# A change to a kernel

A Trainium2 kernel in raw Bass. Each change is traced through the code before it is run; then its result is given, and at the end why.

## The inputs

From the reference program:

~~~python
D_MODEL = 1024
BATCH = 1
SEQ = 4096
DEPTH = 1
DEC_BATCH = 8
DEC_SEQ = 16
PAST_LEN = 1024
CHUNK = 64
PLE_DIM = 256
H_A = 8
DK = 64
DV = 64
W_A = H_A * DV
QKV_A = 2 * H_A * DK + H_A * DV
CONV_W = 4
H_B = 8
D_B = 64
W_B = H_B * D_B
LEFT_CHUNKS = 8
BAND_PAST = LEFT_CHUNKS * CHUNK
MAX_REL = 128
N_REL = 2 * MAX_REL + 1
D_MIX = W_A + W_B
SPLIT_SIZES = (QKV_A, H_A, H_A, W_A, W_B, W_B, W_B, W_B)
D_PROJ = sum(SPLIT_SIZES)
EPS = 1e-6
kernel_name = 'hybrid_gdn_chunkband_streaming_step'
_drawn_inputs = setup_inputs
def setup_inputs(seed: int = 0) -> dict:
    key = jax.random.key(seed)
    ks = jax.random.split(key, 24)
    f32 = jnp.float32
    def nrm(k, shape, s):
        return jax.random.normal(k, shape, f32) * s
    wc = min(BAND_PAST, PAST_LEN)
    dt = jnp.exp(jax.random.uniform(ks[12], (DEPTH, H_A), f32, math.log(1e-3), math.log(1e-1)))
    return {
        'x_prompt': nrm(ks[0], (BATCH, SEQ, D_MODEL), 1.0),
        'x_sample': nrm(ks[1], (DEC_BATCH, DEC_SEQ, D_MODEL), 1.0),
        'state_conv': nrm(ks[2], (DEPTH, DEC_BATCH, CONV_W - 1, QKV_A), 1.0),
        'state_gdn': nrm(ks[3], (DEPTH, DEC_BATCH, H_A, DK, DV), 0.3),
        'cache_k': nrm(ks[4], (DEPTH, DEC_BATCH, wc, H_B, D_B), 1.0),
        'cache_v': nrm(ks[5], (DEPTH, DEC_BATCH, wc, H_B, D_B), 1.0),
        'p_prompt': nrm(ks[6], (DEPTH, BATCH, SEQ, PLE_DIM), 1.0),
        'p_sample': nrm(ks[7], (DEPTH, DEC_BATCH, DEC_SEQ, PLE_DIM), 1.0),
        'ln_g': 1.0 + nrm(ks[8], (DEPTH, D_MODEL), 0.05),
        'w_in': nrm(ks[9], (DEPTH, D_MODEL, D_PROJ), D_MODEL ** -0.5),
        'conv_w': nrm(ks[10], (DEPTH, CONV_W, QKV_A), CONV_W ** -0.5),
        'a_log': jnp.log(jax.random.uniform(ks[11], (DEPTH, H_A), f32, 1.0, 16.0)),
        'dt_bias': dt + jnp.log(-jnp.expm1(-dt)),
        'gdn_norm_g': 1.0 + nrm(ks[13], (DEPTH, DV), 0.05),
        'q_norm_g': 1.0 + nrm(ks[14], (DEPTH, D_B), 0.05),
        'k_norm_g': 1.0 + nrm(ks[15], (DEPTH, D_B), 0.05),
        'rel_bias': nrm(ks[16], (DEPTH, H_B, N_REL), 0.5),
        'w_out': nrm(ks[17], (DEPTH, D_MIX, D_MODEL), D_MIX ** -0.5),
        'w_ple_proj': nrm(ks[18], (DEPTH, PLE_DIM, D_MODEL), PLE_DIM ** -0.5),
        'ple_norm_g': 1.0 + nrm(ks[19], (DEPTH, D_MODEL), 0.05),
        'w_ple_gate': nrm(ks[20], (DEPTH, D_MODEL, D_MODEL), D_MODEL ** -0.5),
    }
def setup_inputs(seed=0):
    import zlib
    import numpy as np
    out = dict(_drawn_inputs(seed))
    spreads = {}
    factors = {'cache_k': 2.782,
     'gdn_norm_g': 3.034,
     'q_norm_g': 8.0,
     'rel_bias': 5.279,
     'ple_norm_g': 3.501}
    for name, (base, spread) in spreads.items():
        noise = np.random.default_rng([zlib.crc32(name.encode()), seed]).standard_normal(out[name].shape)
        drawn = base * np.exp(spread * noise) if base else spread * noise
        out[name] = jnp.asarray(drawn.astype(out[name].dtype))
    for name, factor in factors.items():
        out[name] = (out[name] * factor).astype(out[name].dtype)
    return out
~~~

## The kernel

This version passes the check below. Parts that the changes do not touch are left out, as marked.

~~~python
from contextlib import ExitStack
import concourse.bass as bass
import numpy as np
from concourse import mybir
F32 = mybir.dt.float32
F32R = mybir.dt.float32r
ACT = mybir.ActivationFunctionType
ALU = mybir.AluOpType
AX = mybir.AxisListType
P = 128
EPS = 1e-6
class Phase:
# ... lines 13 to 15 left out
    def sb(self, name, shape, dt=F32):
        return self.stack.enter_context(self.nc.sbuf_tensor(name, shape, dt))
    def ps(self, name, shape, dt=F32):
        return self.stack.enter_context(self.nc.psum_tensor(name, shape, dt))
    def sem(self, name):
        self.sems.append(self.nc.alloc_semaphore(name=name))
        return self.sems[-1]
# ... lines 23 to 28 left out
    for sem, value in regs:
# ... lines 30 to 39 left out
def matmul3(nc, out, x_hi, x_lo, w_hi, w_lo, first, last):
    nc.tensor.matmul(out, x_hi, w_hi, start=first, stop=False)
    nc.tensor.matmul(out, x_hi, w_lo, start=False, stop=False)
    return nc.tensor.matmul(out, x_lo, w_hi, start=False, stop=last)
# ... lines 44 to 47 left out
def weight_hi(e, k, stages, hi, there, hi_ok):
    e.wait_ge(there[k], 16)
    e.activation(hi[k], stages[k % len(stages)], ACT.Copy).then_inc(hi_ok, 1)
def weight_lo(v, k, stages, hi, lo, hi_ok, lo_ok):
    v.wait_ge(hi_ok, k + 1)
    v.tensor_tensor(lo[k], stages[k % len(stages)], hi[k].bitcast(F32), ALU.subtract).then_inc(lo_ok, 1)
def project_a(nc, d, s):
    D, KT, QKV = s.D, s.D // P, s.QKV
    TILES = s.SEQ // P + 1
    BLOCKS = s.SEQ // (2 * P)
# ... lines 58 to 79 stand in the diff
        kq = [ph.sb(f"a_kq{i}", [P, 512]) for i in range(2)]
        qsq = ph.sb("a_qsq", [P, PAIRS, N])
# ... lines 82 to 87 stand in the diff
        var = ph.sb("a_var", [P, 2])
        rstd = ph.sb("a_rstd", [P, 2])
        neg_half = ph.sb("a_neg_half", [P, 2])
        dt_b = ph.sb("a_dt", [2 * HA, 1])
        alog = ph.sb("a_alog", [2 * HA, 1])
# ... lines 93 to 106 stand in the diff
        rated = ph.sem("a_rated")
        w_in = [ph.sem(f"a_w_in{i}") for i in range(SLOTS)]
# ... lines 109 to 117 left out
        full_ok = ph.sem("a_full_ok")
        hi_ok = ph.sem("a_hi_ok")
        lo_ok = ph.sem("a_lo_ok")
        grp_ok = ph.sem("a_grp_ok")
        evac = ph.sem("a_evac")
        halo_in = ph.sem("a_halo_in")
        halo_ok = ph.sem("a_halo_ok")
        conv = ph.sem("a_conv")
        silu = ph.sem("a_silu")
        kq_ps = ph.sem("a_kq_ps")
        kq_ok = ph.sem("a_kq_ok")
        kq_out = [ph.sem(f"a_kq_out{i}") for i in range(2)]
        qsq_ok = ph.sem("a_qsq_ok")
        rows_ps = ph.sem("a_rows_ps")
        rows_ok = ph.sem("a_rows_ok")
        rows_out = ph.sem("a_rows_out")
        ab_ok = ph.sem("a_ab_ok")
        ab_v = ph.sem("a_ab_v")
        ab_s = ph.sem("a_ab_s")
        spilled = [ph.sem(f"a_spilled{i}") for i in range(2)]
# ... lines 138 to 147 stand in the diff
                eng.wait_ge(w_lo_g, upto // 2)
        def lo_part(eng, m, done):
            k, a, b = PIECES[m]
            eng.wait_ge(w_hi_ok, m + 1)
            eng.tensor_tensor(w_lo[:, k, a:b], stage[m % SLOTS][:, 0:b - a], w_hi[:, k, a:b].bitcast(F32),
                              ALU.subtract).then_inc(done, 1)
        block = stack.enter_context(nc.Block())
        @block.sync
        def _(sp):
# ... lines 157 to 167 stand in the diff
                e = f % 2
                for c2 in range(2):
                    there = d.kq[4 * b + f // 2 * 2 + c2, e * PAIRS:(e + 1) * PAIRS]
                    sp.dma_start(there.rearrange("a x j i -> j (a x) i"),
                                 kq[e][c2 * C:(c2 + 1) * C, :].rearrange("j (a i) -> j a i", a=2 * PAIRS)).then_inc(kq_out[e], 16)
            def store_rows(b):
                sp.wait_ge(rows_ok, b + 1)
                for p in range(PAIRS):
                    sp.dma_start(d.ssqT[p::PAIRS, b * N:(b + 1) * N], ssq_rows[32 * p:32 * p + 2, :])\
                        .then_inc(rows_out, 16)
# ... lines 178 to 189 stand in the diff
            load_x(1)
            for m, (k, a, b) in enumerate(PIECES):
# ... lines 192 to 197 stand in the diff
                            sp.dma_start(taps[:, j, :], d.conv_w[j, :].rearrange("(g p) -> p g", p=P)).then_inc(consts, 16)
                        sp.wait_ge(cleared, 2)
                        sp.dma_start(dt_b[0:HA, :], d.dt_bias.rearrange("(h o) -> h o", o=1)).then_inc(consts, 16)
                        sp.dma_start(alog[0:HA, :], d.a_log.rearrange("(h o) -> h o", o=1)).then_inc(consts, 16)
                if m == 16:
                    load_x(2)
                    spill(0)
# ... lines 205 to 239 stand in the diff
            pool.memset(neg_half[:, :], -0.5).then_inc(filled, 1)
            pool.memset(pair_ones[:, :], 0.0).then_inc(filled, 1)
# ... lines 242 to 247 left out
            def norm(t):
                a = t % 2
                pool.wait_ge(ssq_ok, t + 1)
                pool.tensor_scalar(var[:, a:a + 1], ssq[:, a:a + 1], 1.0 / D, EPS, ALU.mult, ALU.add).then_inc(var_ok, 1)
                pool.wait_ge(var_ok, t + 1)
                pool.tensor_tensor(rstd[:, a:a + 1], var[:, a:a + 1], neg_half[:, a:a + 1], ALU.pow).then_inc(rstd_ok, 1)
            def halos(b, g):
                n = G * b + g
                x = raw[n % RING]
                if n >= RING:
                    pool.wait_ge(conv, TAPS * (n - RING + 1))
                if b:
                    pool.wait_ge(halo_ok, n - G + 1)
                pool.tensor_copy(x[:, 0:HALO], halo[:, g, :]).then_inc(halo_in, 1)
                pool.wait_ge(halo_in, n + 1)
                pool.wait_ge(evac, n + 1)
                pool.tensor_copy(halo[:, g, :], x[:, N:]).then_inc(halo_ok, 1)
            def query_squares(b):
                x = act[b % 2][:, 0:PAIRS, :]
                pool.wait_ge(silu, G * b + PAIRS)
                if b:
                    pool.wait_ge(rows_ps, b)
                pool.tensor_tensor(qsq[:, :, :], x, x, ALU.mult).then_inc(qsq_ok, 1)
            norm(0)
            norm(1)
            for i in range(HALVES // 2):
                lo_part(pool, 2 * i + 1, w_lo_g)
            for b in range(BLOCKS):
                ahead = list(tiles_of(b + 1))
                for g in range(G):
# ... lines 278 to 287 stand in the diff
        def _(e):
            def square(t):
                e.wait_ge(x_in[t % 2], 16 * (t // 2 + 1))
                if t:
                    e.wait_ge(ssq_ok, t)
                e.activation(squares[:, :], x_raw[t % 2][:, :], ACT.Square, accum_out=ssq[:, t % 2:t % 2 + 1]).then_inc(ssq_ok, 1)
            def scale(t):
# ... lines 295 to 306 stand in the diff
                e.activation(w_hi[:, k, a:b], stage[m % SLOTS][:, 0:b - a], ACT.Copy).then_inc(w_hi_ok, 1)
            def conv_silu(b, g):
                e.wait_ge(conv, TAPS * (G * b + g + 1))
                e.activation(act[b % 2][:, g, :], act[b % 2][:, g, :], ACT.Silu).then_inc(silu, 1)
            def take_kq(b, f):
                n = 4 * b + f
                e.wait_ge(kq_ps, n + 1)
                if n >= 2:
                    e.wait_ge(kq_out[f % 2], 32 * (n // 2))
                e.activation(kq[f % 2][:, :], psK[:, :], ACT.Copy).then_inc(kq_ok, 1)
            def take_rows(b):
                e.wait_ge(rows_ps, b + 1)
                if b:
                    e.wait_ge(rows_out, 16 * PAIRS * b)
                e.activation(ssq_rows[:, :], psAB[:, N:], ACT.Copy).then_inc(rows_ok, 1)
            square(0)
            square(1)
            scale(0)
            hi_part(0)
            hi_part(1)
            scale(1)
            for m in range(2, HALVES):
                hi_part(m)
                if m == 4:
                    split_hi(0)
                if m == 8:
# ... lines 333 to 362 stand in the diff
                            square(ahead[0])
                        if g == 1:
                            scale(ahead[0])
                        if g == 4:
                            split_hi(ahead[0])
                    if len(ahead) > 1:
                        if g == 5:
                            square(ahead[1])
                        if g == 6:
# ... lines 372 to 384 stand in the diff
            def transposes(t):
                pe.wait_ge(scaled, t + 1)
                if t:
                    pe.wait_ge(full_ok, t)
                for k in range(KT):
                    last = nc.tensor.transpose(psT[:, k * P:(k + 1) * P], x_raw[t % 2][:, k * P:(k + 1) * P], ident[:, :])
                last.then_inc(xT_ps, 1)
            def product(out, cols, b, n, first):
                for k in range(KT):
                    if first is not None:
                        weights_ready(pe, first + k + 1)
# ... lines 396 to 401 stand in the diff
                pe.wait_ge(silu, G * b + 2 * PAIRS)
                if n:
                    pe.wait_ge(kq_ok, n)
                rows_e = slice(f % 2 * C, (f % 2 + 1) * C)
                for p in range(PAIRS):
                    for c2 in range(2):
                        at = slice(a * P + c2 * C, a * P + (c2 + 1) * C)
                        last = nc.tensor.matmul(psK[c2 * C:(c2 + 1) * C, p * 2 * C:(p + 1) * 2 * C], x[rows_e, PAIRS + p, at],
                                                x[rows_e, p:p + PAIRS + 1:PAIRS, at], start=True, stop=True)
# ... lines 411 to 442 stand in the diff
            v.memset(alog[:, :], 0.0).then_inc(cleared, 1)
            v.memset(gate[:, :], 1.0).then_inc(cleared, 1)
            v.memset(gate_s[:, :], 1.0).then_inc(cleared, 1)
            v.wait_ge(cleared, 4)
            v.memset(gate[:, 0:N:C], 0.0).then_inc(cleared, 1)
            v.memset(gate_s[:, 0:N:s.DECT], 0.0).then_inc(cleared, 1)
            v.wait_ge(cleared, 6)
            v.wait_ge(ln_in, 16)
            def full(t):
                v.wait_ge(xT_ps, t + 1)
# ... lines 453 to 464 stand in the diff
                x = raw[n % RING]
                v.wait_ge(evac, n + 1)
                v.wait_ge(halo_in, n + 1)
                if b >= 2 and g == 0:
                    v.wait_ge(stored[b % 2], 16 * (b // 2))
                    v.wait_ge(kq_ps, 4 * (b - 1))
                    v.wait_ge(qsq_ok, b - 1)
                out = act[b % 2][:, g, :]
                done = TAPS * n
                v.tensor_scalar(out, x[:, 0:N], taps[:, 0, g:g + 1], None, ALU.mult).then_inc(conv, 1)
# ... lines 475 to 507 stand in the diff
                    full(0)
                if i == 3:
                    split_lo(0)
                if i == 4:
                    full(1)
                if i == 5:
                    split_lo(1)
            v.wait_ge(consts, 16 * (TAPS + 2))
            v.wait_ge(rated, 1)
            for b in range(BLOCKS):
                ahead = list(tiles_of(b + 1))
                if b == 1:
                    v.wait_ge(w_lo_g, HALVES)
                for g in range(G):
# ... lines 522 to 537 stand in the diff
QKS = 3
def column_parts(j, first, last):
    cuts = (first, COLS_A, last) if first == 0 else (first, last)
    return [(a, min(b, j)) for a, b in zip(cuts, cuts[1:]) if a < j]
def solve_plan(units, own, budget):
    C = 64
    HALF = C // 2
    def row_cost(j, first, last, per, fixed):
        return sum(2 * ((c1 - c0) * (C - 1 - j) * per + fixed) for c0, c1 in column_parts(j, first, last))
    def column_cost(j):
        return row_cost(j, 0, HALF, 1 / 960, 0.17) + (0.7 if j == 1 or j % COPIED == 0 else 0.0)
    v, g, e, sp = [], [], [], []
# ... lines 550 to 561 left out
    for n in range(GROUPS):
# ... lines 563 to 571 left out
        for m in range(8):
            sp += [("sqk", n, m)]
            ahead = 8 * n + m - 1 + QKS
# ... lines 575 to 612 left out
    when, at, left = {}, {k: 0 for k in lists}, {k: 0.0 for k in lists}
    for u in range(-own, units + 200):
        late = u >= units
        for k, todo in lists.items():
            left[k] = 1e9 if late else min(left[k], 0.0) + budget(k, u)
            own_steps = {y for y, _ in todo}
            while at[k] < len(todo) and left[k] > 0:
                step, cost = todo[at[k]]
# ... lines 621 to 630 left out
def project_b(nc, d, s):
    D, KT = s.D, s.D // P
    TILES = s.SEQ // P + 1
# ... lines 634 to 637 left out
    C, HA = s.DV, s.HA
    CHUNKS = (TILES - 1) * P // C
    CC = CHUNKS // GROUPS
    LEAD, XBUFS, BANKS, STAGES, PRE, FILL, LAG = 2, 2, 5, 2, 4, 6, 3
# ... lines 642 to 666 left out
    with ExitStack() as stack:
        ph = Phase(nc, stack)
        w_hi = [ph.sb(f"b_w_hi{i}", [P, KT, W], F32R) for i in range(3)]
        w_lo = [ph.sb(f"b_w_lo{i}", [P, KT, W], F32R) for i in range(3)]
        stage = [ph.sb(f"b_stage{i}", [P, W]) for i in range(STAGES)]
        x_full = [ph.sb(f"b_x_full{i}", [P, KT, P]) for i in range(2)]
        xT_hi = [ph.sb(f"b_xT_hi{i}", [P, KT, P], F32R) for i in range(XBUFS)]
        xT_lo = [ph.sb(f"b_xT_lo{i}", [P, KT, P], F32R) for i in range(XBUFS)]
        ROWS = 3
# ... lines 676 to 688 left out
        decays = ph.sb("b_decays", [P, 2, C])
# ... lines 690 to 699 left out
        w_in = [ph.sem(f"b_w_in{i}") for i in range(STAGES)]
# ... lines 701 to 703 left out
        hi_ok = ph.sem("b_hi_ok")
# ... lines 705 to 713 left out
        stored = [ph.sem(f"b_stored{i}") for i in range(ROWS)]
# ... lines 715 to 739 left out
        def out_free(eng, u):
            if u >= ROWS:
                eng.wait_ge(stored[u % ROWS], 16 * (u // ROWS))
# ... lines 743 to 752 left out
        def recurrence(eng, counter, tmp, n, j, first, last, made, col=None):
            N, U = matrices(n)
# ... lines 755 to 757 left out
            if col is not None:
                if j == 1 or j % COPIED == 0:
                    block = slice(j // COPIED * COPIED, (j // COPIED + 1) * COPIED)
                    eng.tensor_copy(col[:, :, :], N[:, :, block].rearrange("p i j -> p j i")).then_inc(counter, 1)
# ... lines 762 to 775 left out
            for x, (c0, c1) in enumerate(parts):
                eng.wait_ge(counter, made["mult", x])
                eng.tensor_tensor(U[:, c0:c1, j + 1:], U[:, c0:c1, j + 1:], views[x], ALU.add).then_inc(counter, 1)
# ... lines 779 to 784 left out
        def _(sp):
            def load_x(n):
                if n >= 2:
                    sp.wait_ge(lo_ok, n - 1)
                sp.dma_start(x_full[n % 2][:, :, :], d.xT[visits[n][0]]).then_inc(x_in[n % 2], 16)
            def load_w(seg, k):
# ... lines 791 to 793 left out
                there, ok, count = staged(seg, k)
                at = FIRST + seg * W
                sp.dma_start(there, d.w_in[k * P:(k + 1) * P, at:at + W]).then_inc(ok, 16)
            def store(u):
                n, seg = units[u]
                if u in gains:
                    sp.wait_ge(gained, gains.index(u) + 1)
                elif u < HEADS:
                    sp.wait_ge(normed, u + 1)
                else:
                    sp.wait_ge(taken, u - HEADS + 1)
                t = visits[n][0]
                sp.dma_start(d.rows_b[t * P:(t + 1) * P, seg * W:(seg + 1) * W], rows[u % ROWS][:, :])\
                    .then_inc(stored[u % ROWS], 16)
            def solve(u):
                for step in plan["sp"].get(u, ()):
                    kind, n, m = (step + (0, 0))[:3]
# ... lines 811 to 841 left out
                    else:
                        sp.wait_ge(v_beta, n + 1)
                        sp.wait_ge(g_beta, 2 * (n + 1))
                        U = matrices(n)[1]
# ... lines 846 to 878 left out
        def _(pool):
# ... lines 880 to 884 left out
            def solve(u):
                for step in plan["g"].get(u, ()):
                    kind, n, x = (step + (0, 0))[:3]
                    N, U = matrices(n)
# ... lines 889 to 940 left out
        def _(e):
            def weight(seg, k):
                there, ok, count = staged(seg, k)
# ... lines 944 to 947 left out
            def split_hi(n):
                e.wait_ge(x_in[n % 2], 16 * (n // 2 + 1))
                if n >= XBUFS:
                    e.wait_ge(prod, ends[n - XBUFS] + 1)
                e.activation(xT_hi[n % XBUFS][:, :, :], x_full[n % 2][:, :, :], ACT.Copy).then_inc(hi_ok, 1)
            def solve(u):
                for step in plan["e"].get(u, ()):
                    kind, n, x = (step + (0, 0))[:3]
# ... lines 956 to 966 left out
                    else:
                        N, U = matrices(n)
# ... lines 969 to 1022 left out
        def _(v):
# ... lines 1024 to 1028 left out
            def split_lo(n):
                v.wait_ge(hi_ok, n + 1)
                v.tensor_tensor(xT_lo[n % XBUFS][:, :, :], x_full[n % 2][:, :, :], xT_hi[n % XBUFS][:, :, :].bitcast(F32),
                                ALU.subtract).then_inc(lo_ok, 1)
            def solve(u):
                for step in plan["v"].get(u, ()):
                    kind, n, x = (step + (0, 0))[:3]
                    N, U = matrices(n)
# ... lines 1037 to 1112 left out
    G, TAPS, HALO = s.QKV // P, s.CONVW, s.CONVW - 1
# ... lines 1114 to 1117 left out
        ph = Phase(nc, stack)
        xs = ph.sb("c_xs", [P, G, NS, HALO + TS])
        fresh = ph.sb("c_fresh", [P, G, P])
        last = ph.sb("c_last", [P, G, HALO])
# ... lines 1122 to 1135 left out
        conv = ph.sem("c_conv")
        silu = ph.sem("c_silu")
        rows_ps = ph.sem("c_rows_ps")
        rows_ok = ph.sem("c_rows_ok")
        stored = ph.sem("c_stored")
# ... lines 1141 to 1210 left out
    def next(self):
        return self.plus(1)
# ... lines 1213 to 1220 left out
    ok = j <= i
# ... lines 1222 to 1228 left out
    H, C = s.HA, s.DV
# ... lines 1230 to 1235 left out
        ph = Phase(nc, stack)
# ... lines 1237 to 1254 left out
        S = some("S", [P, PAIRS, C], 2)
# ... lines 1256 to 1305 left out
        stored = [ph.sem(f"d_stored{i}") for i in range(2)]
# ... lines 1307 to 1341 left out
            def store(t):
                sp.wait_ge(g_out, t + 1)
                sp.dma_start(d.mixed[t * P:(t + 1) * P, 0:W], out[t % 2][:, :]).then_inc(stored[t % 2], 16)
# ... lines 1345 to 1594 left out
    H, C = s.HA, s.DV
# ... lines 1596 to 1615 left out
        ph = Phase(nc, stack)
# ... lines 1617 to 1631 left out
        KT, QT, KS, QS = (ph.sb(f"e_{k}", [P, PAIRS, P]) for k in ("KT", "QT", "KS", "QS"))
# ... lines 1633 to 1636 left out
        S = ph.sb("e_S", [P, PAIRS, NS, P])
# ... lines 1638 to 1648 left out
        stored = ph.sem("e_stored")
# ... lines 1650 to 1721 left out
            def transposes(bank, src):
                for p in range(PAIRS):
                    last = nc.tensor.transpose(ps[bank][:, p * P:(p + 1) * P], src(p), ident[:, :])
                last.then_inc(t_ok, 1)
# ... lines 1726 to 1911 left out
    H, N = s.HB, s.NREL
    with ExitStack() as stack:
        ph = Phase(nc, stack)
        ext = ph.sb("r_ext", [H, s.EXT])
        loaded, filled, stored = ph.sem("r_loaded"), ph.sem("r_filled"), ph.sem("r_stored")
# ... lines 1917 to 1932 left out
def attend(nc, d, s):
    NT = s.SEQ // P
    H, C = s.HB, s.DB
    PAIRS, W = H // 2, H * C
    BACK = s.BAND // P
    KEYS = s.BAND + P
# ... lines 1939 to 1943 left out
        ph = Phase(nc, stack)
        KT = ph.sb("f_KT", [P, PAIRS, s.SEQ])
# ... lines 1946 to 1950 left out
        neg = [ph.sb(f"f_neg{i}", [P, KEYS]) for i in range(2)]
# ... lines 1952 to 1988 left out
        stored = [ph.sem(f"f_stored{i}") for i in range(2)]
# ... lines 1990 to 2022 left out
            def store(a):
                sp.wait_ge(out_ok, a.t + 1)
                sp.dma_start(d.mixed[slice(a.t * P, (a.t + 1) * P), W:2 * W], out[a.b][:, :]).then_inc(stored[a.b], 16)
# ... lines 2026 to 2259 left out
def attend_sample(nc, d, s):
    NS, TS = s.DECB, s.DECT
    H, C = s.HB, s.DB
    PAIRS, W = H // 2, H * C
    KT, KEYS = s.BAND // P, s.BAND + TS
# ... lines 2265 to 2269 left out
        ph = Phase(nc, stack)
# ... lines 2271 to 2284 left out
        neg, prob = ph.sb("g_neg", [P, KEYS]), ph.sb("g_prob", [P, KEYS])
# ... lines 2286 to 2288 left out
        own = ph.sb("g_own", [P, H])
# ... lines 2290 to 2309 left out
        stored = ph.sem("g_stored")
# ... lines 2311 to 2510 left out
def combine(nc, d, s):
    D, KT = s.D, s.D // P
# ... lines 2513 to 2515 left out
    TILES = s.SEQ // P + 1
    BANK = 512
    HALVES = D // BANK
    WEIGHTS = PT + MT + KT
# ... lines 2520 to 2522 left out
        ph = Phase(nc, stack)
        w_hi = ph.sb("h_w_hi", [P, WEIGHTS, D], F32R)
        w_lo = ph.sb("h_w_lo", [P, WEIGHTS, D], F32R)
# ... lines 2526 to 2545 left out
        psG = ph.ps("h_psG", [P, D])
        consts = ph.sem("h_consts")
        filled = ph.sem("h_filled")
        w_in = [ph.sem(f"h_w_in{k}") for k in range(WEIGHTS)]
# ... lines 2550 to 2561 left out
        stored = [ph.sem(f"h_stored{i}") for i in range(2)]
# ... lines 2563 to 2666 left out
            def product(ps, hi, lo, first_k, kt, done, each_half):
                for n in range(HALVES):
                    for k in range(kt):
                        last = matmul3(nc, ps[:, half(n)], hi[:, k, :], lo[:, k, :], w_hi[:, first_k + k, half(n)],
                                       w_lo[:, first_k + k, half(n)], k == 0, k == kt - 1)
                    if each_half or n == HALVES - 1:
                        last.then_inc(done, 1)
# ... lines 2674 to 2777 left out
    d.x_p, d.x_s = x_prompt[0], x_sample.rearrange("b t c -> (b t) c")
    d.ln_g, d.w_in, d.conv_w, d.a_log, d.dt_bias = ln_g[0], w_in[0], conv_w[0], a_log[0], dt_bias[0]
# ... lines 2780 to 2790 left out
        return nc.dram_tensor(name, shape, F32, kind="Internal").ap()
    T = s.SEQ + P
    d.qkvT = scratch("qkvT", [s.QKV, T])
    d.gcT = scratch("gcT", [s.HA, T])
    d.betaT = scratch("betaT", [s.HA, T])
# ... lines 2796 to 2803 left out
    d.rawT_s = scratch("rawT_s", [s.QKV, P])
    d.mixed = scratch("mixed", [T, 2 * s.HB * s.DB])
    d.xT = scratch("xT", [T // P + 1, P, s.D // P, P])
# ... lines 2807 to 2821 left out
    _, s.SEQ, s.D = inputs["x_prompt"].shape
    s.DECB, s.DECT, _ = inputs["x_sample"].shape
    _, s.CONVW, s.QKV = inputs["conv_w"].shape
    s.HA = inputs["a_log"].shape[1]
# ... lines 2826 to 2849 left out
~~~

## The check

Each version is built for the chip and then run in the instruction-level simulator with its race detector on. The run must end, and the outputs must be finite and agree with the reference within bounds. A version can fail by a data race, a semaphore race, a deadlock, NaN or inf, wrong values, a read of memory that it has not written, or a refusal by the build. The simulator fills memory that was never written with NaN and refuses most reads of bytes that still belong to an earlier tile.

## Change 1, to the kernel above

~~~diff
--- before.py
+++ after.py
@@ -58,22 +58,28 @@
     G = QKV // P
     HA, N, HALO, TAPS = s.HA, 2 * P, s.CONVW - 1, s.CONVW
     C = s.DV
-    WCOLS = QKV + 2 * HA
+    PARTS, PCOLS, ROWS_S = 4, 32, 3
+    MIDDLE = BLOCKS // 2
+    SAMPLE = 2 * MIDDLE + 2
+    order = list(range(SAMPLE)) + [TILES - 1] + list(range(SAMPLE, TILES - 1))
+    sets = list(range(MIDDLE + 1)) + [None] + list(range(MIDDLE + 1, BLOCKS))
     PAIRS = HA // 2
     RING, SLOTS = 6, 7
-    CUTS = [0, 3 * P, 6 * P, 9 * P, WCOLS]
+    CUTS = [0, 3 * P, 6 * P, 9 * P, QKV]
     PIECES = [(k, CUTS[i], CUTS[i + 1]) for i in range(4) for k in range(KT)]
     WIDEST = max(b - a for k, a, b in PIECES)
     HALVES = len(PIECES) // 2
     with ExitStack() as stack:
         ph = Phase(nc, stack)
-        w_hi = ph.sb("a_w_hi", [P, KT, WCOLS], F32R)
-        w_lo = ph.sb("a_w_lo", [P, KT, WCOLS], F32R)
+        w_hi = ph.sb("a_w_hi", [P, KT, QKV], F32R)
+        w_lo = ph.sb("a_w_lo", [P, KT, QKV], F32R)
         x_raw = [ph.sb(f"a_x{i}", [P, D]) for i in range(2)]
         squares = ph.sb("a_squares", [P, D], mybir.dt.bfloat16)
         x_full = [ph.sb(f"a_x_full{i}", [P, KT, P]) for i in range(2)]
-        xT_hi = [ph.sb(f"a_xT_hi{i}", [P, KT, N], F32R) for i in range(2)]
-        xT_lo = [ph.sb(f"a_xT_lo{i}", [P, KT, N], F32R) for i in range(2)]
+        room = [N + P if b == MIDDLE % 2 else N for b in range(2)]
+        xT_hi = [ph.sb(f"a_xT_hi{i}", [P, KT, room[i]], F32R) for i in range(2)]
+        xT_lo = [ph.sb(f"a_xT_lo{i}", [P, KT, room[i]], F32R) for i in range(2)]
+        raw_s = [ph.sb(f"a_raw_s{i}", [P, P]) for i in range(ROWS_S)]
         raw = [ph.sb(f"a_raw{i}", [P, HALO + N]) for i in range(RING)]
         halo = ph.sb("a_halo", [P, G, HALO])
         act = [ph.sb(f"a_act{i}", [P, G, N]) for i in range(2)]
@@ -82,6 +88,7 @@
         ssq_rows = ph.sb("a_ssq_rows", [P, N])
         pair_ones = ph.sb("a_pair_ones", [P, 32])
         taps = ph.sb("a_taps", [P, TAPS, G])
+        w_ab = ph.sb("a_w_ab", [P, KT, PCOLS])
         lnT = ph.sb("a_lnT", [P, KT])
         ident = ph.sb("a_ident", [P, P])
         ssq = ph.sb("a_ssq", [P, 2])
@@ -93,14 +100,18 @@
         rate = ph.sb("a_rate", [2 * HA, 1])
         gate = ph.sb("a_gate", [2 * HA, N])
         gate_s = ph.sb("a_gate_s", [2 * HA, N])
-        xa, na, u, en, w, ln_w, c, sp_, gc, beta = (ph.sb(f"a_{k}", [2 * HA, N]) for k in (
-            "xa", "na", "u", "en", "w", "ln_w", "c", "softplus", "gc", "beta"))
+        xa, na, u, en, ln_w, sp_, gc, beta = (ph.sb(f"a_{k}", [2 * HA, N]) for k in (
+            "xa", "na", "u", "en", "ln_w", "softplus", "gc", "beta"))
+        w, c = na, u
         nx, rx, g_, bden = sp_, c, ln_w, w
         psT = ph.ps("a_psT", [P, KT * P])
         psG = [ph.ps(f"a_psG{i}", [P, 512]) for i in range(4)]
         psAB = ph.ps("a_psAB", [P, 512])
         psK = ph.ps("a_psK", [P, 512])
         ln_in = ph.sem("a_ln_in")
+        w_ab_in = ph.sem("a_w_ab_in")
+        evac_s = ph.sem("a_evac_s")
+        rows_s = [ph.sem(f"a_rows_s{i}") for i in range(ROWS_S)]
         consts = ph.sem("a_consts")
         filled = ph.sem("a_filled")
         cleared = ph.sem("a_cleared")
@@ -138,10 +149,34 @@
         stored = [ph.sem(f"a_stored{i}") for i in range(2)]
         ab_stored = ph.sem("a_ab_stored")
         last_rows = ph.sem("a_last_rows")
-        V_AB, S_AB = 11, 3
+        V_AB, S_AB = 10 + PARTS, 3
         stage = [act[1][:, :, :].rearrange("p g n -> p (g n)")[:, i * WIDEST:(i + 1) * WIDEST] for i in range(SLOTS)]
         def tiles_of(b):
-            return range(2 * b, min(2 * b + 2, TILES))
+            if b == BLOCKS:
+                return range(0)
+            first = 2 * b + (1 if b > MIDDLE else 0)
+            return range(first, first + (3 if b == MIDDLE else 2))
+        def place(t):
+            b = next(b for b in range(BLOCKS) if t in tiles_of(b))
+            return b, t - tiles_of(b)[0]
+        def ab_done(q):
+            before = sum(len(sets_tiles(x)) for x in range(q + 1))
+            return before
+        def sets_tiles(q):
+            return [SAMPLE] if sets[q] is None else [t for t in tiles_of(sets[q]) if t != SAMPLE]
+        gate_steps = {(b, g): [] for b in range(BLOCKS) for g in range(G)}
+        for q, b in enumerate(sets):
+            at, own = (MIDDLE, (9, 10, 11, 12, 13, 14, 15)) if b is None else (b, (0, 1, 2, 3, 4, 5, 6)) if b == MIDDLE else \
+                (b, (4, 5, 6, 7, 8, 9, 10)) if b == MIDDLE + 1 else (b, (5, 6, 7, 8, 9, 10, 11)) if b == 0 else \
+                (b, (0, 1, 3, 4, 6, 7, 8))
+            for kind, g in zip(("sum", "neg", "exp", "plus", "ln", "scan", "beta"), own):
+                gate_steps[at + g // G, g % G].append((kind, q))
+        product_at = {(0, 2): [0, 1], (MIDDLE, 8): [SAMPLE]}
+        for b in range(1, BLOCKS):
+            for x, t in enumerate(t for t in tiles_of(b) if t != SAMPLE):
+                product_at[(b - 1, (9, 11)[x]) if b != MIDDLE + 1 else (b, 1 + x)] = [t]
+        def stores_of(upto):
+            return sum(32 if b is None else 64 for b in sets[:upto])
         def weights_ready(eng, upto):
             eng.wait_ge(w_lo_v, (upto + 1) // 2)
             if upto > 1:
@@ -157,11 +192,11 @@
             def load_x(t):
                 if t >= 2:
                     sp.wait_ge(xT_ps, t - 1)
-                src = d.x_p[t * P:(t + 1) * P, :] if t < TILES - 1 else d.x_s
+                src = d.x_p[order[t] * P:(order[t] + 1) * P, :] if t != SAMPLE else d.x_s
                 sp.dma_start(x_raw[t % 2][:, :], src).then_inc(x_in[t % 2], 16)
             def spill(t):
                 sp.wait_ge(full_ok, t + 1)
-                sp.dma_start(d.xT[t], x_full[t % 2][:, :, :]).then_inc(spilled[t % 2], 16)
+                sp.dma_start(d.xT[order[t]], x_full[t % 2][:, :, :]).then_inc(spilled[t % 2], 16)
             def store_kq(b, f):
                 n = 4 * b + f
                 sp.wait_ge(kq_ok, n + 1)
@@ -178,12 +213,20 @@
             def store(b):
                 sp.wait_ge(silu, G * (b + 1))
                 sp.dma_start(d.qkvB[b], act[b % 2][:, :, :]).then_inc(stored[b % 2], 16)
-                sp.wait_ge(ab_v, V_AB * (b + 1))
-                n = N // C
+            def store_s(g):
+                sp.wait_ge(evac_s, g + 1)
+                sp.dma_start(d.rawT_s[g * P:(g + 1) * P, :], raw_s[g % ROWS_S][:, :]).then_inc(rows_s[g % ROWS_S], 16)
+            def store_gates(q):
+                sp.wait_ge(ab_v, V_AB * (q + 1))
+                b, n, ok = sets[q], N // C, ab_stored
+                if b is None:
+                    sp.dma_start(d.gcT[:, s.SEQ:], gc[0:HA, 0:P]).then_inc(ok, 16)
+                    sp.dma_start(d.betaT[:, s.SEQ:], beta[HA:2 * HA, 0:P]).then_inc(ok, 16)
+                    return
                 for x, there in ((gc[0:HA, :], d.gcC), (beta[HA:2 * HA, :], d.betaC)):
                     for e in range(2):
                         sp.dma_start(there[n * b:n * (b + 1), e * PAIRS:(e + 1) * PAIRS].rearrange("n h i -> h n i"),
-                                     x[e::2, :].rearrange("h (n i) -> h n i", n=n)).then_inc(ab_stored, 16)
+                                     x[e::2, :].rearrange("h (n i) -> h n i", n=n)).then_inc(ok, 16)
             load_x(0)
             with nc.allow_non_contiguous_dma(reason="small per-channel constants, once"):
                 sp.dma_start(lnT[:, :], d.ln_g.rearrange("(k p) -> p k", p=P)).then_inc(ln_in, 16)
@@ -192,6 +235,8 @@
                 if m >= SLOTS:
                     weights_ready(sp, m - SLOTS + 1)
                 sp.dma_start(stage[m % SLOTS][:, 0:b - a], d.w_in[k * P:(k + 1) * P, a:b]).then_inc(w_in[m % SLOTS], 16)
+                if m == 12:
+                    sp.dma_start(w_ab[:, :, :], d.w_in[:, QKV:QKV + PCOLS].rearrange("(k p) c -> p k c", p=P)).then_inc(w_ab_in, 16)
                 if m == 5:
                     with nc.allow_non_contiguous_dma(reason="small per-channel constants, once"):
                         for j in range(TAPS):
@@ -205,35 +250,42 @@
                 if m == 20:
                     load_x(3)
                     spill(1)
-            for b in range(BLOCKS + 1):
+            for b in range(BLOCKS):
                 if b:
                     for f in range(4):
                         store_kq(b - 1, f)
-                for t in tiles_of(b + 1):
+                        if b == MIDDLE:
+                            store_s(f)
+                for x, t in enumerate(tiles_of(b + 1)):
                     if t + 2 < TILES:
                         load_x(t + 2)
                     spill(t)
-                    if b and t % 2 == 0:
+                    if b == MIDDLE:
+                        for g in (range(4, 8), range(8, G))[x]:
+                            store_s(g)
+                    if b and x == 1:
                         store_rows(b - 1)
-                if b == BLOCKS:
+                    if b == MIDDLE + 1 and x == 0:
+                        store_gates(sets.index(None))
+                if b == BLOCKS - 1:
                     store_rows(b - 1)
-                else:
-                    store(b)
+                store_gates(sets.index(b))
+                store(b)
+            for f in range(4):
+                store_kq(BLOCKS - 1, f)
+            store_rows(BLOCKS - 1)
             with nc.allow_non_contiguous_dma(reason="three columns, once"):
                 sp.wait_ge(halo_ok, G * BLOCKS)
                 sp.dma_start(d.lastT.rearrange("(g p) t -> p g t", p=P), halo[:, :, :]).then_inc(last_rows, 16)
-            sp.wait_ge(evac, G * (BLOCKS + 1))
-            sp.dma_start(d.rawT_s.rearrange("(g p) t -> p g t", p=P), act[0][:, :, 0:P]).then_inc(last_rows, 16)
-            sp.wait_ge(ab_v, V_AB * (BLOCKS + 1))
-            sp.dma_start(d.gcT[:, s.SEQ:], gc[0:HA, 0:P]).then_inc(ab_stored, 16)
-            sp.dma_start(d.betaT[:, s.SEQ:], beta[HA:2 * HA, 0:P]).then_inc(ab_stored, 16)
             for i in range(2):
                 sp.wait_ge(stored[i], 16 * (BLOCKS // 2))
                 sp.wait_ge(kq_out[i], 32 * 2 * BLOCKS)
                 sp.wait_ge(spilled[i], 16 * ((TILES + 1 - i) // 2))
             sp.wait_ge(rows_out, 16 * PAIRS * BLOCKS)
-            sp.wait_ge(ab_stored, 64 * BLOCKS + 32)
-            sp.wait_ge(last_rows, 32)
+            sp.wait_ge(ab_stored, stores_of(len(sets)))
+            sp.wait_ge(last_rows, 16)
+            for i in range(ROWS_S):
+                sp.wait_ge(rows_s[i], 16 * (G // ROWS_S))
         @block.gpsimd
         def _(pool):
             identity(pool, ident, filled)
@@ -278,10 +330,12 @@
                     halos(b, g)
                     if b == 0 and g < HALVES // 2:
                         lo_part(pool, HALVES + 2 * g + 1, w_lo_g)
-                    if g == 0:
+                    if g == 0 and ahead:
                         norm(ahead[0])
                     if g == 5 and len(ahead) > 1:
                         norm(ahead[1])
+                    if g == 8 and len(ahead) > 2:
+                        norm(ahead[2])
                     if g == 8:
                         query_squares(b)
         @block.scalar
@@ -295,12 +349,11 @@
                 e.wait_ge(rstd_ok, t + 1)
                 e.activation(x_raw[t % 2][:, :], x_raw[t % 2][:, :], ACT.Copy, scale=rstd[:, t % 2:t % 2 + 1]).then_inc(scaled, 1)
             def split_hi(t):
-                b, a = t // 2, t % 2
+                b, a = place(t)
                 e.wait_ge(full_ok, t + 1)
                 if b >= 2:
                     e.wait_ge(grp_ok, G * (b - 1))
-                    e.wait_ge(ab_ok, b - 1)
-                e.activation(xT_hi[b % 2][:, :, a * P:(a + 1) * P], x_full[a][:, :, :], ACT.Copy).then_inc(hi_ok, 1)
+                e.activation(xT_hi[b % 2][:, :, a * P:(a + 1) * P], x_full[t % 2][:, :, :], ACT.Copy).then_inc(hi_ok, 1)
             def hi_part(m):
                 k, a, b = PIECES[m]
                 e.wait_ge(w_in[m % SLOTS], 16 * (m // SLOTS + 1))
@@ -333,30 +386,36 @@
                     split_hi(1)
             e.wait_ge(consts, 16 * (TAPS + 2))
             e.activation(rate[:, :], alog[:, :], ACT.Exp).then_inc(rated, 1)
-            for b in range(BLOCKS + 1):
+            def gates(kind, q):
+                at, n = V_AB * q + PARTS, N if sets[q] is not None else P
+                if kind == "exp":
+                    e.wait_ge(ab_v, at + 2)
+                    e.activation(u[:, :], na[:, :], ACT.Exp).then_inc(ab_s, 1)
+                    e.activation(en[:, :], xa[:, :], ACT.Exp, scale=-1.0).then_inc(ab_s, 1)
+                elif kind == "ln":
+                    e.wait_ge(ab_v, at + 3)
+                    e.activation(ln_w[:, :], w[:, :], ACT.Ln).then_inc(ab_s, 1)
+            for b in range(BLOCKS):
                 ahead = list(tiles_of(b + 1))
                 for g in range(G):
                     n = G * b + g
                     e.wait_ge(grp_ok, n + 1)
-                    if b == BLOCKS:
-                        if g == 0:
-                            e.wait_ge(stored[0], 16 * (BLOCKS // 2))
-                            e.wait_ge(kq_ps, 4 * (BLOCKS - 1))
-                            e.wait_ge(qsq_ok, BLOCKS - 1)
-                        e.activation(act[0][:, g, 0:P], psG[g % 4][:, 0:P], ACT.Copy).then_inc(evac, 1)
-                    else:
-                        if n >= RING:
-                            e.wait_ge(conv, TAPS * (n - RING + 1))
-                            e.wait_ge(halo_ok, n - RING + 1)
-                        e.activation(raw[n % RING][:, HALO:], psG[g % 4][:, 0:N], ACT.Copy).then_inc(evac, 1)
-                        if g >= 1:
-                            conv_silu(b, g - 1)
+                    if b == MIDDLE:
+                        if g >= ROWS_S:
+                            e.wait_ge(rows_s[g % ROWS_S], 16 * (g // ROWS_S))
+                        e.activation(raw_s[g % ROWS_S][:, :], psG[g % 4][:, N:N + P], ACT.Copy).then_inc(evac_s, 1)
+                    if n >= RING:
+                        e.wait_ge(conv, TAPS * (n - RING + 1))
+                        e.wait_ge(halo_ok, n - RING + 1)
+                    e.activation(raw[n % RING][:, HALO:], psG[g % 4][:, 0:N], ACT.Copy).then_inc(evac, 1)
+                    if g >= 1:
+                        conv_silu(b, g - 1)
                     if b == 0 and g < HALVES // 2:
                         hi_part(HALVES + 2 * g)
                         hi_part(HALVES + 2 * g + 1)
                     if b and g < 4:
                         take_kq(b - 1, g)
-                    if b and g == 7:
+                    if b and g == 8:
                         take_rows(b - 1)
                     if ahead:
                         if g == 0:
@@ -372,13 +431,19 @@
                             scale(ahead[1])
                         if g == 9:
                             split_hi(ahead[1])
-                if b < BLOCKS:
-                    conv_silu(b, G - 1)
-                e.wait_ge(ab_v, V_AB * b + 3)
-                e.activation(u[:, :], na[:, :], ACT.Exp).then_inc(ab_s, 1)
-                e.activation(en[:, :], xa[:, :], ACT.Exp, scale=-1.0).then_inc(ab_s, 1)
-                e.wait_ge(ab_v, V_AB * b + 4)
-                e.activation(ln_w[:, :], w[:, :], ACT.Ln).then_inc(ab_s, 1)
+                    if len(ahead) > 2:
+                        if g == 7:
+                            square(ahead[2])
+                        if g == 9:
+                            scale(ahead[2])
+                        if g == 11:
+                            split_hi(ahead[2])
+                    for step in gate_steps[b, g]:
+                        gates(*step)
+                conv_silu(b, G - 1)
+            for f in range(4):
+                take_kq(BLOCKS - 1, f)
+            take_rows(BLOCKS - 1)
         @block.tensor
         def _(pe):
             pe.wait_ge(filled, 7)
@@ -396,6 +461,22 @@
                     last = matmul3(nc, out, w_hi[:, k, cols], w_lo[:, k, cols], xT_hi[b % 2][:, k, 0:n],
                                    xT_lo[b % 2][:, k, 0:n], k == 0, k == KT - 1)
                 return last
+            def gate_product(t):
+                b, a = place(t)
+                q = sets.index(None) if t == SAMPLE else sets.index(b)
+                at = slice(0, P) if t == SAMPLE else slice(a * P, (a + 1) * P)
+                pe.wait_ge(full_ok, t + 1)
+                if t == 0:
+                    pe.wait_ge(w_ab_in, 16)
+                if q:
+                    pe.wait_ge(ab_v, V_AB * (q - 1) + PARTS)
+                if b >= 2:
+                    pe.wait_ge(rows_ok, b - 1)
+                for k0 in range(0, KT, PARTS):
+                    for x in range(PARTS):
+                        last = nc.tensor.matmul(psAB[PCOLS * x:PCOLS * (x + 1), at], w_ab[:, k0 + x, :], x_full[t % 2][:, k0 + x, :],
+                                                start=k0 == 0, stop=k0 + PARTS == KT)
+                last.then_inc(ab_ok, 1)
             def keys_queries(b, f):
                 a, x = f // 2, act[b % 2]
                 n = 4 * b + f
@@ -411,32 +492,41 @@
                 last.then_inc(kq_ps, 1)
             def query_sums(b):
                 pe.wait_ge(qsq_ok, b + 1)
-                pe.wait_ge(ab_v, V_AB * b + 1)
+                q = sets.index(min(b + 1, BLOCKS - 1))
+                pe.wait_ge(ab_v, V_AB * q + PARTS)
                 for p in range(PAIRS):
                     last = nc.tensor.matmul(psAB[32 * p:32 * (p + 1), N:], pair_ones[:, :], qsq[:, p, :], start=True, stop=True)
                 last.then_inc(rows_ps, 1)
             transposes(0)
             transposes(1)
-            for b in range(BLOCKS + 1):
+            for b in range(BLOCKS):
                 own, ahead = tiles_of(b), list(tiles_of(b + 1))
                 n = P * len(own)
                 pe.wait_ge(lo_ok, own[-1] + 1)
                 for g in range(G):
                     if G * b + g >= 4:
                         pe.wait_ge(evac, G * b + g - 3)
+                        if b == MIDDLE and g >= 4:
+                            pe.wait_ge(evac_s, g - 3)
+                        elif b == MIDDLE + 1 and g < 4:
+                            pe.wait_ge(evac_s, G + g - 3)
                     first = KT * (g // 3) if b == 0 and g % 3 == 0 else None
                     product(psG[g % 4][:, 0:n], slice(g * P, (g + 1) * P), b, n, first).then_inc(grp_ok, 1)
                     if b and g < 4:
                         keys_queries(b - 1, g)
-                    if b and g == 5:
+                    if b and g == 7:
                         query_sums(b - 1)
                     if g == 3 and ahead:
                         transposes(ahead[0])
                     if g == 8 and len(ahead) > 1:
                         transposes(ahead[1])
-                if b:
-                    pe.wait_ge(rows_ok, b)
-                product(psAB[0:2 * HA, 0:n], slice(QKV, WCOLS), b, n, None).then_inc(ab_ok, 1)
+                    if g == 10 and len(ahead) > 2:
+                        transposes(ahead[2])
+                    for t in product_at.get((b, g), ()):
+                        gate_product(t)
+            for f in range(4):
+                keys_queries(BLOCKS - 1, f)
+            query_sums(BLOCKS - 1)
         @block.vector
         def _(v):
             v.memset(dt_b[:, :], 0.0).then_inc(cleared, 1)
@@ -453,12 +543,13 @@
                 if t >= 2:
                     v.wait_ge(spilled[t % 2], 16 * (t // 2))
                     v.wait_ge(lo_ok, t - 1)
+                    v.wait_ge(ab_ok, t - 1)
                 v.tensor_tensor(x_full[t % 2][:, :, :], psT[:, :].rearrange("p (k n) -> p k n", k=KT),
                                 lnT[:, :].unsqueeze(2).to_broadcast([P, KT, P]), ALU.mult).then_inc(full_ok, 1)
             def split_lo(t):
-                b, a = t // 2, t % 2
+                b, a = place(t)
                 v.wait_ge(hi_ok, t + 1)
-                v.tensor_tensor(xT_lo[b % 2][:, :, a * P:(a + 1) * P], x_full[a][:, :, :],
+                v.tensor_tensor(xT_lo[b % 2][:, :, a * P:(a + 1) * P], x_full[t % 2][:, :, :],
                                 xT_hi[b % 2][:, :, a * P:(a + 1) * P].bitcast(F32), ALU.subtract).then_inc(lo_ok, 1)
             def convolve(b, g):
                 n = G * b + g
@@ -475,33 +566,45 @@
                 for j in range(1, TAPS):
                     v.wait_ge(conv, done + j)
                     v.scalar_tensor_tensor(out, x[:, j:j + N], taps[:, j, g:g + 1], out, ALU.mult, ALU.add).then_inc(conv, 1)
-            def decays(b, gates):
-                at = V_AB * b
-                n = P * len(tiles_of(b))
-                v.wait_ge(ab_ok, b + 1)
-                v.tensor_scalar(xa[:, 0:n], psAB[0:2 * HA, 0:n], dt_b[:, :], None, ALU.add).then_inc(ab_v, 1)
-                v.wait_ge(ab_v, at + 1)
-                v.tensor_scalar(nx[:, :], xa[:, :], -1.0, None, ALU.mult).then_inc(ab_v, 1)
-                v.wait_ge(ab_v, at + 2)
-                v.tensor_tensor(na[:, :], xa[:, :], nx[:, :], ALU.min).then_inc(ab_v, 1)
-                v.wait_ge(ab_s, S_AB * b + 1)
-                v.tensor_scalar(w[:, :], u[:, :], 1.0, None, ALU.add).then_inc(ab_v, 1)
-                v.wait_ge(ab_v, at + 4)
-                v.scalar_tensor_tensor(c[:, :], w[:, :], -1.0, u[:, :], ALU.add, ALU.subtract).then_inc(ab_v, 1)
-                v.wait_ge(ab_v, at + 5)
-                v.wait_ge(ab_s, S_AB * b + 3)
-                v.tensor_tensor(sp_[:, :], ln_w[:, :], c[:, :], ALU.subtract).then_inc(ab_v, 1)
-                v.wait_ge(ab_v, at + 6)
-                v.scalar_tensor_tensor(rx[:, :], xa[:, :], 0.0, sp_[:, :], ALU.max, ALU.add).then_inc(ab_v, 1)
-                v.wait_ge(ab_v, at + 7)
-                v.tensor_scalar(g_[:, :], rx[:, :], rate[:, :], -1.0, ALU.mult, ALU.mult).then_inc(ab_v, 1)
-                v.wait_ge(ab_v, at + 8)
-                if b:
-                    v.wait_ge(ab_stored, 64 * b)
-                v.tensor_tensor_scan(gc[:, :], gates[:, :], g_[:, :], 0.0, ALU.mult, ALU.add).then_inc(ab_v, 1)
-                v.tensor_scalar(bden[:, :], en[:, :], 1.0, None, ALU.add).then_inc(ab_v, 1)
-                v.wait_ge(ab_v, at + 10)
-                v.reciprocal(beta[:, :], bden[:, :]).then_inc(ab_v, 1)
+            def gates(kind, q):
+                at = V_AB * q + PARTS - 1
+                n, sample = (P, True) if sets[q] is None else (N, False)
+                if kind == "sum":
+                    v.wait_ge(ab_ok, ab_done(q))
+                    if q:
+                        v.wait_ge(ab_v, V_AB * q)
+                        v.wait_ge(ab_s, S_AB * q)
+                    v.tensor_scalar(xa[:, 0:n], psAB[0:2 * HA, 0:n], dt_b[:, :], None, ALU.add).then_inc(ab_v, 1)
+                    for x in range(1, PARTS):
+                        v.wait_ge(ab_v, V_AB * q + x)
+                        v.tensor_tensor(xa[:, 0:n], xa[:, 0:n], psAB[PCOLS * x:PCOLS * x + 2 * HA, 0:n], ALU.add).then_inc(ab_v, 1)
+                elif kind == "neg":
+                    v.wait_ge(ab_v, at + 1)
+                    v.tensor_scalar(nx[:, :], xa[:, :], -1.0, None, ALU.mult).then_inc(ab_v, 1)
+                    v.wait_ge(ab_v, at + 2)
+                    v.tensor_tensor(na[:, :], xa[:, :], nx[:, :], ALU.min).then_inc(ab_v, 1)
+                elif kind == "plus":
+                    v.wait_ge(ab_s, S_AB * q + 1)
+                    v.tensor_scalar(w[:, :], u[:, :], 1.0, None, ALU.add).then_inc(ab_v, 1)
+                    v.wait_ge(ab_v, at + 4)
+                    v.scalar_tensor_tensor(c[:, :], w[:, :], -1.0, u[:, :], ALU.add, ALU.subtract).then_inc(ab_v, 1)
+                elif kind == "scan":
+                    v.wait_ge(ab_v, at + 5)
+                    v.wait_ge(ab_s, S_AB * q + 3)
+                    v.tensor_tensor(sp_[:, :], ln_w[:, :], c[:, :], ALU.subtract).then_inc(ab_v, 1)
+                    v.wait_ge(ab_v, at + 6)
+                    v.scalar_tensor_tensor(rx[:, :], xa[:, :], 0.0, sp_[:, :], ALU.max, ALU.add).then_inc(ab_v, 1)
+                    v.wait_ge(ab_v, at + 7)
+                    v.tensor_scalar(g_[:, :], rx[:, :], rate[:, :], -1.0, ALU.mult, ALU.mult).then_inc(ab_v, 1)
+                    v.wait_ge(ab_v, at + 8)
+                    if q:
+                        v.wait_ge(ab_stored, stores_of(q))
+                    v.tensor_tensor_scan(gc[:, :], (gate_s if sample else gate)[:, :], g_[:, :], 0.0, ALU.mult, ALU.add)\
+                        .then_inc(ab_v, 1)
+                elif kind == "beta":
+                    v.tensor_scalar(bden[:, :], en[:, :], 1.0, None, ALU.add).then_inc(ab_v, 1)
+                    v.wait_ge(ab_v, at + 10)
+                    v.reciprocal(beta[:, :], bden[:, :]).then_inc(ab_v, 1)
             for i in range(HALVES // 2):
                 lo_part(v, 2 * i, w_lo_v)
                 if i == 2:
@@ -522,16 +625,20 @@
                     convolve(b, g)
                     if b == 0 and g < HALVES // 2:
                         lo_part(v, HALVES + 2 * g, w_lo_v)
-                    if g == 3:
+                    if g == 3 and ahead:
                         full(ahead[0])
-                    if g == 4:
+                    if g == 4 and ahead:
                         split_lo(ahead[0])
                     if g == 8 and len(ahead) > 1:
                         full(ahead[1])
                     if g == 9 and len(ahead) > 1:
                         split_lo(ahead[1])
-                decays(b, gate)
-            decays(BLOCKS, gate_s)
+                    if g == 10 and len(ahead) > 2:
+                        full(ahead[2])
+                    if g == 11 and len(ahead) > 2:
+                        split_lo(ahead[2])
+                    for step in gate_steps[b, g]:
+                        gates(*step)
 GROUPS = 4
 COLS_A = 8
 COPIED = 8
~~~

### Trace

1. The hunks, in order.
- Constants: `PARTS, PCOLS, ROWS_S = 4, 32, 3`; BLOCKS=16, TILES=33, G=12, KT=8, MIDDLE=8, SAMPLE=18; `order`, `sets` (17 entries, `None` at 9). `w_hi`, `w_lo` lose 16 columns; `xT_hi[0]`, `xT_lo[0]` widen to 384; `raw_s` is new.
- `w_ab` [128, 8, 32].
- `w, c = na, u` aliases; semaphores `w_ab_in`, `evac_s`, `rows_s`.
- `V_AB` = 14; `tiles_of`, `place`, `ab_done`, `gate_steps`, `product_at`, `stores_of`.
- Sync: `order` in loads and spills, `store_s`, `store_gates`, the `w_ab` load, loop and final waits.
- Pool: third `norm`.
- ScalarE: `split_hi` by `place`, `gates`, `raw_s` copy from `psG`, `take_rows` at g=8, third tile.
- TensorE: `gate_product` into `psAB[:, 0:256]`, `query_sums` at g=7, `evac_s` waits.
- VectorE: `ab_ok` wait in `full`, `gates` replaces `decays`, third tile.

2. Indices. `tiles_of(8)` = 16, 17, 18; `tiles_of(9)` = 19, 20; `tiles_of(15)` = 31, 32. `order[18]` = 32, `order[19]` = 18, `order[32]` = 31, so `d.xT` keeps its old layout. `product_at`: (0,2) gives 0, 1; (b-1,9) and (b-1,11) give block b's tiles; (8,8) gives 18; (9,1), (9,2) give 19, 20. Products are issued in tile order, so `ab_ok` counts t+1. `ab_done` gives 2, 18, 19, 21, 33 for q = 0, 8, 9, 10, 16, which matches.

3. Space. Per partition: +8192 (`xT`), +1536 (`raw_s`), +1024 (`w_ab`), -1024 (weights), -2048 (`w`, `c`): net +7680 bytes. The printed tensors of the old version sum to about 199 KB: weights 99328, `x_raw` 8192, `squares` 2048, `x_full` 8192, `xT` 32768, `raw` 6216, `act` 24576, `kq` 4096, `qsq` 4096, `ssq_rows` 1024, gates 12288, small ones about 1050; in bytes 203874. New total 211554, against about 208 KiB: about 1,200 bytes spare before padding. Allocator padding is not printed. PSUM stays at 2+4+1+1 = 8 banks.

4. `gate_product` operands. Stationary `w_ab[:, k, :]` is fp32 [128, 32], moving `x_full` fp32 [128, 128], output at partitions 0, 32, 64, 96. The Trainium skill, TensorE: Matmul & The Clock Gate, allows column tiles at those four starts. `w_ab` is written by the DMA at m=12 and awaited by `pe.wait_ge(w_ab_in, 16)`; columns 1536..1568 lie inside `w_in`. Each quadrant has its own group (start at k0=0, stop at k0=4). The second tile's start clears bits only after the first tile's group has finished, so its sums survive. The sum reads `xa` from SBUF and one PSUM input, which is legal.

5. Do the aliases clobber live data? `na`/`w`/`bden` share one tensor, and so do `u`/`c`/`rx`. "plus" writes `w` after `ab_s >= 3q+1`, the Exp that read `na`. `c` is written in place over `u` after `at + 4`. `Ln` waits `14q+7`, the `w` write. `bden` follows the scan's wait on `3q+3`. The next set's "sum" waits `14q` and `3q`. `beta` is rewritten after the scan step's `ab_stored` wait. Closed by those waits; the increments count 4+2+2+4+2 = 14.

6. `psAB` is one bank: gate sums in columns 0..255, query sums in 256..511, all four quadrants. The Trainium skill, PSUM — Partial Sum Buffer, makes any two engines on one bank and quadrant a collision, disjoint columns included. Pairs:
- Product against VectorE "sum" of the previous set: `pe.wait_ge(ab_v, V_AB * (q - 1) + PARTS)`.
- "sum" against product: `ab_done(q)`.
- `query_sums(b')` against "sum" of block b'+1: waits `14q+4` for that set. The following sum needs products issued after `query_sums`.
- Product against ScalarE `take_rows`: the product for block b runs at (b-1, 9), and `take_rows(b-2)` sits at (b-1, 8); `rows_ok >= b-1` orders it. `gate_product(18)` at (8,8) has b=8, so it waits `rows_ok >= 7`, which is `take_rows(6)`. But `query_sums(7)` ran at (8,7), and `take_rows(7)` reads `psAB[:, N:]` on ScalarE at (8,8).

7. Is `take_rows(7)` ordered against `gate_product(18)`? ScalarE at g=8 waits `grp_ok >= 105`, copies, increments `evac` to 105, then runs `take_rows(7)` on `rows_ps >= 8`. TensorE issues group (8,8), which raises `grp_ok` to 105, then `transposes(20)`, then `gate_product(18)` with waits `full_ok >= 19`, `ab_v >= 116`, `rows_ok >= 7`. `full_ok` 19 came at (7,10); `ab_v` 116 came at (8,0). `transposes(20)` waits `scaled >= 21`, from ScalarE's `scale(ahead[1])` at about g=6, and `full_ok >= 20`, from `full(19)` at VectorE's (8,3). None of these follows `take_rows(7)`, whose completion makes `rows_ok` 8. In the other direction `take_rows(7)` never waits on `ab_ok`. So TensorE writes columns 0..127 of the bank in all quadrants while ScalarE may read columns 256..511. Both start right after group (8,8) finishes, so overlap is likely. The VectorE sum of set 9 at (8,9) waits only `ab_ok >= 19` plus `convolve(8,9)`'s `evac >= 106`; that increment comes later on ScalarE's strict FIFO. The bytes are disjoint, so this is a bank conflict and not a byte race.

8. Is there a wait cycle around the middle block? `full(20)` at VectorE (8,8) needs `ab_ok >= 19` and `xT_ps >= 21`, both from TensorE (8,8): met. `full(19)` needs `ab_ok >= 18`, from (7,11). `full(21)` at (9,3) needs `ab_ok >= 20`, from (9,1), whose `ab_v >= 130` is the sum at (8,9). Sync in block 8: `store_kq(7,f)`, `store_s(f)`, `load_x(21)` (`xT_ps >= 20`, (8,3)), `spill(19)`, `store_s(4..7)`, `load_x(22)`, `spill(20)` (`full_ok >= 21`), `store_s(8..11)`, `store_rows(7)`. ScalarE g=7 needs `rows_s[1] >= 32`, from `store_s(4)`; g=10 needs `store_s(7)`; g=11 needs `store_s(8)`, behind `full(20)`, which needs only `evac >= 105`. No cycle.

9. Third tile in block 7 (ahead 16, 17, 18). Sync issues `load_x(18)` after `xT_ps >= 17` at (7,3), so `square(18)` at g=7 proceeds. `scale(18)` comes after `split_hi(17)` at g=9, which needs `full(17)`: `ab_ok >= 16` from (6,11), met. `transposes(18)` at g=10 then has `scaled` 19. `gate_product(16)` at (7,9) precedes `full(18)`, which waits `ab_ok >= 17`. `load_x(20)` needs `xT_ps >= 19`, from (7,10). Every wait has an earlier producer.

10. Gate stores. Set 9's scan and beta fall at (9,2), (9,3); the scan waits `stores_of(9)` = 576, from `store_gates(8)` at the end of sync block 8. `store_gates(9)` follows `spill(21)`; `full(21)` is at VectorE (9,3), and set 10's scan at (9,9) waits 608. `query_sums(8)` at (9,7) waits the sum of set 10 at (9,4). Block 0: sum at g=5, `query_sums(0)` at (1,7). Final `rows_s` counts are 64 each, `ab_stored` 1056. These agree.

11. `psG` in block 8: the `raw_s` copy and the `raw` copy are both ScalarE's, and TensorE's reuse waits on `evac` and `evac_s`. `xT_hi[0]` columns 256..383 are written by `split_hi(18)` under `grp_ok >= 84`. The removed `ab_ok` wait there guarded a product that no longer reads `xT`.

12. Weighing. Space is close but appears to fit, and no deadlock or value fault emerged. The one unordered pair is `gate_product(18)` against `take_rows(7)` on the `psAB` bank, unordered on every schedule. The run should fail there as a PSUM bank conflict, unless the detector compares bytes only.

Verdict before the run: it fails with a data race (chance of passing: 25 in 100).

### Result

The version failed with a data race.

~~~text
PsumBankConflict: PSUM bank conflict (core 0): Activation READ(a_psAB) and the earlier PE WRITE(a_psAB) both use PSUM bank 6, partitions 0-31, and nothing orders them: the earlier instruction is PE instruction #3125 and engine Activation is only synchronized with PE instructions through #3112.
Prior Instruction I-7345 :  PE Matmult out=[dt.float32@a_psAB_set:[[512, 32], [1, 128]]] in=[dt.float32@a_x_full0_set+512:[[1024, 128], [1, 128]], dt.float32@a_w_ab_set+128:[[256, 128], [1, 32]]] start_tensor_calc=False stop_tensor_calc=True tile_size=(128, 32) tile_position=(0, 0) 
Current Instruction I-3078 : ACT Activation wait:S[a_rows_out]>=448 out=[dt.float32@a_ssq_rows_set:[[256, 128], [1, 256]]] in=[dt.float32@a_psAB_set+256:[[512, 128], [1, 256]], 0, 1, 0] func=ActivationFunctionType.Copy  update:S[a_rows_ok]++1
~~~

## Trying a fix

Step 7 found this. `S[a_rows_out]>=448` is 64 * 7, so the Activation read is `take_rows(7)`; the PE write, `a_x_full0` with `a_w_ab` offset 128 (k = 4), is `gate_product(18)`. Its `rows_ok` wait of 7 must become 8, for this tile only.

~~~diff
--- before.py
+++ after.py
@@ -472,5 +472,5 @@
                     pe.wait_ge(ab_v, V_AB * (q - 1) + PARTS)
                 if b >= 2:
-                    pe.wait_ge(rows_ok, b - 1)
+                    pe.wait_ge(rows_ok, b if t == SAMPLE else b - 1)
                 for k0 in range(0, KT, PARTS):
                     for x in range(PARTS):
~~~

The wait for 8 puts `gate_product(18)` after `take_rows(7)`, and through `ab_ok` also orders the sum of set 9 behind that read. No cycle arises: `take_rows(7)` needs `query_sums(7)`, group (8,8) and `store_s(5)`, none of which needs this product. Every other product of blocks 2 and up already waits for the newest `query_sums` copy; those of blocks 0 and 1 are issued before the first `query_sums`. The tail is ordered by `kq_ok`. The remaining risk is a later fault in blocks 8 to 15 or wrong values, neither yet exercised. Chance of passing: 83 in 100.

The patched version passed the check.

The run confirms the wait and shows that the rest of the change passes in the simulator; the patched version was not run on a chip. The patch cures the fault. It gives up the overlap of `gate_product(18)` with `take_rows(7)`. Another place to mend is `product_at`: issued at (8,6), before `query_sums(7)`, the product would be covered by the old value 7. No run tested that.

## Why change 1 failed

The rule that decides the case comes from the Trainium skill, PSUM — Partial Sum Buffer: two engines may not touch one bank and quadrant at once, even on disjoint columns.

Before the change the product ran at the end of block b behind `pe.wait_ge(rows_ok, b)`, which named the newest copy. On a chip an overlap would raise `PSUM_COLLISION` and could corrupt the copied sums (not run).

The trace in hindsight. The verdict before the run was right, and step 7 decided it. One clause of step 7 was too narrow: the sum of set 9 does not wait only on `ab_ok >= 19` and `evac >= 106`, since it also waits `ab_v >= 126` and `ab_s >= 27`. Both come from the steps of set 8 and do not change the conclusion. Step 8's clause that `full(20)` needs only `evac >= 105` was too narrow as well: besides the `ab_ok >= 19` and `xT_ps >= 21` named earlier in that step, it waits `lo_ok >= 19` and 160 on `spilled[0]`, both from block 7. With the patch `ab_ok >= 19` also follows `take_rows(7)`, at ScalarE's g=8, which comes before the g=11 wait on `store_s(8)`, so there is still no cycle. The space total of step 3 left out padding; the build accepted the version. Step 12's doubt about a detector that compares bytes only is settled: it checks bank and partitions. The trace named no second fault, and the patched version passed, which bears out the wait-cycle checks of steps 8 to 10 for the simulator.

To carry over. When an extra, off-schedule matmul is placed into a PSUM bank that another engine also reads, recompute its wait value at the loop position where it is issued, not from the block that owns its data. Disjoint columns of one bank and quadrant still need an ordering between engines.
